# A change to a kernel

A Trainium2 kernel in raw Bass. Each change is traced through the code before it is run; then its result is given, and at the end why.

## The inputs

From the reference program:

~~~python
D_MODEL = 1024
BATCH = 1
SEQ = 512
DEPTH = 2
GRID_W = 64
CTX_LEN = 256
HEAD_DIM = 64
BRANCH_W = 256
N_BRANCH = 4
A_Q_HEADS = 4
A_KV_HEADS = 2
D_Q_HEADS = 4
D_KV_HEADS = 2
FNET_GROUPS = 4
SGU_GROUPS = 4
GROUP_W = 64
CHUNK = 128
Q_BLOCK = 128
WINDOW = 128
ROPE_BASE = 10000.0
EPS = 1e-6
KV_W = 128
IN_SIZES = (BRANCH_W, KV_W, KV_W, BRANCH_W,
            BRANCH_W, KV_W, KV_W, BRANCH_W,
            BRANCH_W, BRANCH_W,
            BRANCH_W, BRANCH_W, BRANCH_W)
IN_W = 9 * BRANCH_W + 4 * KV_W
CHUNK_2 = 64
ROPE_THETA = 10000.0
NORM_EPS = 1e-6
F32 = jnp.float32
SSM_HEAD_DIM = 64
SSM_HEADS = D_MODEL // SSM_HEAD_DIM
SSM_INNER = SSM_HEADS * SSM_HEAD_DIM
SSM_STATE = 128
SSM_GROUPS = 2
CONV_WIDTH = 4
SSM_CONV_CH = SSM_INNER + 2 * SSM_GROUPS * SSM_STATE
DIFF_HEAD_DIM = 64
DIFF_HEADS = D_MODEL // (2 * DIFF_HEAD_DIM)
DIFF_WIDTH = DIFF_HEADS * 2 * DIFF_HEAD_DIM
EVEN_SIZES = (SSM_INNER, SSM_CONV_CH, SSM_HEADS, DIFF_WIDTH, DIFF_WIDTH, DIFF_WIDTH)
def setup_inputs(seed=0):
    out = dict(first_inputs(seed))
    for name, value in second_inputs(seed + 1).items():
        if name != "x":
            out[name + "_2"] = value
    return out
def setup_inputs(seed=0):
    import zlib
    import numpy as np
    out = dict(_drawn_inputs(seed))
    spreads = {}
    factors = {'ctx': 3.239,
     'norm_w': 6.703,
     'qn_a': 8.0,
     'kn_a': 8.0,
     'qn_d': 8.0,
     'kn_d': 8.0,
     'sink_d': 8.0,
     'b_sp': 8.0,
     'b_merge': 8.0,
     'norm_mix_2': 20.873,
     'ev_conv_b_2': 58.688,
     'ev_d_skip_2': 200.0,
     'ev_gate_norm_2': 64.0,
     'ev_subln_2': 64.0,
     'od_lam_re_2': 64.0,
     'od_lam_im_2': 37.272,
     'od_log_step_2': 42.32,
     'od_b_re_2': 54.544,
     'od_b_im_2': 54.12,
     'od_c_re_2': 53.008,
     'od_c_im_2': 54.224,
     'od_d_skip_2': 64.0,
     'od_b_glu_2': 200.0,
     'od_q_norm_2': 200.0,
     'od_kv_norm_2': 200.0,
     'norm_ffn_2': 34.674,
     'norm_final_2': 186.497,
     'ev_lambdas_2': 3.704}
    for name, (base, spread) in spreads.items():
        noise = np.random.default_rng([zlib.crc32(name.encode()), seed]).standard_normal(out[name].shape)
        drawn = base * np.exp(spread * noise) if base else spread * noise
        out[name] = jnp.asarray(drawn.astype(out[name].dtype))
    for name, factor in factors.items():
        out[name] = (out[name] * factor).astype(out[name].dtype)
    return out
~~~

## The kernel

This version passes the check below. Parts that the changes do not touch are left out, as marked.

~~~python
import concourse.bass as bass
from concourse import mybir
from contextlib import ExitStack
import numpy as np
F32 = mybir.dt.float32
I32 = mybir.dt.int32
ACT = mybir.ActivationFunctionType
ALU = mybir.AluOpType
AX = mybir.AxisListType
P = 128
D = 1024
KD = D // P
SEQ = 512
CTX = 256
TOK = SEQ + CTX
XT_TILES = SEQ // P
TILES = TOK // P
# ... lines 18 to 21 left out
BANK = 512
# ... lines 23 to 39 left out
        self.at, self.n = {}, 0
# ... lines 41 to 89 left out
    units = [(b, t, h) for b in range(2) for t in range(XT_TILES) for h in range(4)]
# ... lines 91 to 93 left out
def unit_keys(b, t):
    if t >= XT_TILES:
        lo, hi = 0, 0
    elif b == 0:
        lo, hi = 0, XT_TILES
    else:
        lo, hi = max(0, t - 1), min(XT_TILES, t + 2)
    return lo * P, (hi - lo) * P, list(range(lo, hi)) + list(range(XT_TILES, TILES))
UNITS0 = [0, len(attention_units(0)), len(attention_units(0)) + len(attention_units(1))]
def build(nc, xt, ctxt, cvec, pack1, w_fnet, w_ada, w_in, w_br, w_merge, w_out,
          pos, pack2, s5_bc, ev_w_in, ev_w_out, od_w_in, w_glu, w_uq, w_ukv, od_w_out, ffn_gate, ffn_up, ffn_down, out):
    ctx = ExitStack()
    with ctx:
        def sem(name):
            return ctx.enter_context(nc.semaphore(name))
        arena = ctx.enter_context(nc.sbuf_tensor("arena", [P, 53120], F32))
        psum = ctx.enter_context(nc.psum_tensor("psum", [P, 8 * BANK], F32))
        where = [0]
        def take(*shape, at=None):
            n = int(np.prod(shape))
            start = where[0] if at is None else at
            if at is None:
                where[0] += n
            assert start + n <= 53120, (start, n)
            ap = arena[:, start:start + n]
            if len(shape) > 1:
                names = "abcd"[:len(shape)]
                ap = ap.rearrange(f"p ({' '.join(names)}) -> p {' '.join(names)}",
                                  **{x: s for x, s in zip(names[1:], shape[1:])})
            return ap
# ... lines 124 to 130 left out
        cols = take(64)
# ... lines 132 to 147 left out
        gate = take(4, 2, TOK)
        vv_at = where[0]
        vv = take(2, TILES, P)
        bf = take(TILES, PANEL)
        cv = take(TILES, PANEL)
        scr = where[0]
        sq = take(3, TOK, at=scr)
# ... lines 155 to 162 stand in the diff
        where[0] = scr + 9 * TOK
        sgu = t1
        pk2_at = vv_at
        pk2 = take(PACK2.n, at=pk2_at)
        assert PACK2.n <= scr - vv_at
# ... lines 168 to 176 left out
        B = scr + 6 * TOK
# ... lines 178 to 189 left out
        dtx, dte, dtt, dta, dec, ddt = (take(SEQ, at=scr + n * SEQ) for n in range(6))
        prev = take(3, D, at=B)
        bcs, tm, em = (take(2, SEQ, at=scr + n * 1024) for n in range(3))
# ... lines 193 to 195 left out
        cosd, sind = take(SEQ, at=scr), take(SEQ, at=scr + SEQ)
        raw2 = take(2, SEQ, at=scr + 1024)
        ang, cnt, swp = (take(SEQ, at=scr + 2048 + n * SEQ) for n in range(3))
        posi = take(SEQ, at=B)
        pr2 = take(2, 2, SEQ, at=scr)
        pr2T = take(2, SEQ, at=scr + 2048)
        dg2 = take(2, 2, P, at=scr + 3072)
        lamw = take(128, at=B + 512)
        hid = take(KF, SEQ, at=A)
        sg = take(2, SEQ, at=scr)
# ... lines 206 to 219 left out
        WT = take(S5G, P, at=scr)
# ... lines 221 to 225 left out
        ysb = take(S5J, S5G, 16, at=scr)
# ... lines 227 to 231 left out
        ident, ones = c1("ident"), c1("ones")
        ident2, ones2 = c2("ident"), c2("ones")
# ... lines 234 to 242 left out
        act_order, dve_order, pool_order = sem("act_order"), sem("dve_order"), sem("pool_order")
        silu_ready = sem("silu_ready")
        squared, summed = sem("squared"), sem("summed")
        var_ready, std_ready = sem("var_ready"), sem("std_ready")
        scaled = sem("scaled")
# ... lines 248 to 254 stand in the diff
        sgu_done = sem("sgu_done")
        gate_sig, merge_used, merge_added = sem("gate_sig"), sem("merge_used"), sem("merge_added")
# ... lines 257 to 274 left out
        roped = sem("roped")
        swapped = sem("swapped")
# ... lines 277 to 283 stand in the diff
        mixed2 = sem("mixed2")
        sub_squared = sem("sub_squared")
# ... lines 286 to 302 left out
        qm_roped = sem("qm_roped")
        qm_swapped = sem("qm_swapped")
# ... lines 305 to 311 stand in the diff
        mixed3 = sem("mixed3")
        odout_added = sem("odout_added")
# ... lines 314 to 329 left out
        maxed2 = sem("maxed2")
        maxed3 = sem("maxed3")
# ... lines 332 to 357 left out
        def _(sp):
# ... lines 359 to 468 left out
        def _(pe):
# ... lines 470 to 499 left out
            def win(l):
# ... lines 501 to 504 left out
                for n, (p, kind, m, _) in enumerate(jobs):
# ... lines 506 to 525 left out
            def qk_norm(l):
                for b in range(2):
# ... lines 528 to 531 left out
                    for t in range(3):
                        if l == 0 or t == 2:
                            last = mm(psum[:, 3 * BANK + t * CTX:3 * BANK + (t + 1) * CTX], c1("block_ones"),
# ... lines 535 to 541 left out
            def attention(l):
                units = attention_units(l)
                base = UNITS0[l]
                def scores(u):
                    b, t, h = units[u]
                    first, n_x, _ = unit_keys(b, t)
                    if u >= 2:
                        pe.wait_ge(exped, base + u - 1)
                    r = 64 * (h // 2)
                    q = qk[r:r + 64, 3 * b + h % 2, t * P:(t + 1) * P]
                    o = (u % 2) * 2 * BANK
                    if n_x:
# ... lines 554 to 579 stand in the diff
                        scores(u)
                    if 0 <= u - 1 < len(units):
# ... lines 582 to 587 stand in the diff
                        last = mm(psum[:, 7 * BANK + (2 * pr + c) * P:7 * BANK + (2 * pr + c + 1) * P], c1(m), wf[:, l, pr, :],
                                  start=True, stop=True)
                last.then_inc(fnet_w, 1)
                cs_x = c1("cs_x", XT_TILES, 2, SEQ)
                cs_c = c1("cs_ctx", 2, 2 * CTX)
# ... lines 593 to 604 left out
                for pr in range(2):
# ... lines 606 to 609 left out
                    if l == 0:
                        for c in range(2):
                            last = mm(psum[:, o + BANK:o + BANK + CTX], wfc[:, pr, c, :], ff[:, pr, c, SEQ:TOK],
# ... lines 613 to 623 left out
            def merge(l):
                q0 = PANEL0[f"merge{l}"]
                width = TOK if l == 0 else SEQ
                def turn(i, first):
                    pe.wait_ge(br_loaded, i * 16 + 64 * l + 16)
                    for r in range(4):
                        s = turn_ready(q0 + r, i * 2)
                        w = slot_view(s, KD, PANEL)
                        for m in range(2):
# ... lines 633 to 641 left out
                            for k in range(2):
                                lw = brs[:, 2 * r + k, m * P:(m + 1) * P]
                                last = mm(psum[:, o + 2 * BANK:o + 3 * BANK], lw, gate[:, r, k, 0:SEQ], start=k == 0, stop=k == 1)
                                if l == 0:
                                    last = mm(psum[:, o + 3 * BANK:o + 3 * BANK + CTX], lw, gate[:, r, k, SEQ:TOK],
# ... lines 647 to 738 left out
            def ssd_heads():
# ... lines 740 to 744 left out
                def outputs(h):
                    pe.wait_ge(head_mixed, h + 1)
                    t, r = h // 2, 64 * (h % 2)
                    if t >= 4 and h % 2 == 0:
                        pe.wait_ge(y_used, t - 3)
                    for c in range(NCH):
                        o = (t % 4) * BANK + c * P
                        last = mm(psum[r:r + 64, o:o + P], xdt[:, c, h * 64:(h + 1) * 64], em[:, h % 2, c * P:(c + 1) * P],
                                  start=True, stop=c == 0)
                        if c:
                            last = mm(psum[r:r + 64, o:o + P], prev[:, c - 1, h * 64:(h + 1) * 64], cd[:, h % 2, c * P:(c + 1) * P],
                                      start=False, stop=True)
                    last.then_inc(y_summed, 1)
                for h in range(SSM_HEADS + 1):
                    if h < SSM_HEADS:
                        decay(h)
                    if h >= 1:
                        outputs(h - 1)
# ... lines 763 to 791 left out
            def diff_attention():
                units = [(h, i) for h in range(8) for i in range(4)]
                def scores(u):
                    h, i = units[u]
                    if u >= 2:
                        pe.wait_ge(p2_ready, u - 1)
# ... lines 798 to 800 left out
                        r = slice(64 * a, 64 * a + 64)
                        last = mm(psum[:, o:o + n], qk2[r, h, i * P:(i + 1) * P], qk2[r, 8 + h, 0:n], start=True, stop=True)
# ... lines 803 to 815 stand in the diff
                    pe.wait_ge(p2T_ready, u + 1)
                    if u >= 2:
                        pe.wait_ge(o2_used, u - 1)
# ... lines 819 to 821 left out
                    last.then_inc(mixed2, 1)
# ... lines 823 to 829 left out
            def subln():
# ... lines 831 to 921 left out
            def s5_outputs():
# ... lines 923 to 932 left out
                for t in range(4):
                    for j in range(S5J):
                        last = nc.tensor.transpose(psum[:, (4 + t) * BANK + j * S5K:(4 + t) * BANK + (j + 1) * S5K],
                                                   ysb[0:64, j, 8 * t:8 * t + 8, :].rearrange("p g h -> p (g h)"), ident2[0:64, 0:64])
                    last.then_inc(y_turned, 1)
            def od_low():
                q0 = PANEL0["od_low"]
# ... lines 940 to 969 left out
            def mla():
                units = [(h, i) for h in range(MLAH) for i in range(4)]
                def scores(u):
                    h, i = units[u]
                    if u >= 2:
                        pe.wait_ge(p3_ready, u - 1)
                    n = (i + 1) * P
                    mm(psum[:, (u % 2) * BANK:(u % 2) * BANK + n], qm[0:96, h, i * P:(i + 1) * P], km[0:96, h, 0:n], start=True, stop=True)\
# ... lines 978 to 989 stand in the diff
                    pe.wait_ge(p3T_ready, u + 1)
                    if u >= 2:
                        pe.wait_ge(o3_used, u - 1)
# ... lines 993 to 995 left out
                    last.then_inc(mixed3, 1)
# ... lines 997 to 1020 left out
            for stage in (lambda: norm("mix0", SEQ), ev_zx, ssd_prep, ssd_states, ssd_heads, lambda: norm("gate", SEQ), ev_qkv,
                          diff_attention, subln, ev_out, lambda: norm("ffn0", SEQ), lambda: ffn_up_(0), lambda: ffn_down_(0),
                          lambda: norm("mix1", SEQ), od_in, s5_weights, s5_states, s5_outputs, lambda: norm("q", SEQ),
                          lambda: norm("kv", SEQ), od_low, mla, glu, od_out_, lambda: norm("ffn1", SEQ), lambda: ffn_up_(1),
# ... lines 1025 to 1028 left out
        def _(act):
# ... lines 1030 to 1049 left out
            def win(l):
                for n, (p, kind, m, e) in enumerate(win_jobs(l)):
# ... lines 1052 to 1056 left out
                    if kind == "z":
                        br = {2: 0, 5: 1, 7: 2, 10: 3}[p]
                        last = f(gate[:, br, m, 0:width], psum[:, b:b + width], ACT.Silu)
# ... lines 1060 to 1064 left out
            def qk_norm(l):
                for b in range(2):
# ... lines 1067 to 1074 left out
                    lo = 3 * SEQ if l == 0 else 3 * SEQ + 2 * CTX
# ... lines 1076 to 1079 left out
            def attention(l):
                units = attention_units(l)
                base = UNITS0[l]
                def exps(u):
                    b, t, h = units[u]
                    n_x = unit_keys(b, t)[1]
# ... lines 1086 to 1109 stand in the diff
                for pr in range(2):
                    act.wait_ge(dft_time, 2 * l + pr + 1)
                    last = f(ff[:, pr, :, 0:SEQ], psum[:, 2 * pr * BANK:2 * (pr + 1) * BANK].rearrange("p (c n) -> p c n", c=2), ACT.Copy)
                    if l == 0:
                        last = f(ff[:, pr, :, SEQ:TOK], psum[:, (4 + pr) * BANK:(5 + pr) * BANK].rearrange("p (c n) -> p c n", c=2), ACT.Copy)
# ... lines 1115 to 1155 left out
            def ssd_prep():
# ... lines 1157 to 1160 left out
                order(f(e, e, ACT.Exp, scale=-1.0))
                f(cols[0:16, 0:1], c2("a_log")[0:16, :], ACT.Exp)
# ... lines 1163 to 1167 left out
                f(cb.rearrange("p g n -> p (g n)"), psum[:, 0:2 * BANK], ACT.Copy)
                f(btok.rearrange("p c g n -> p (c g n)"), psum[:, 2 * BANK:4 * BANK], ACT.Copy)
            def ssd_heads():
                def rows(h):
# ... lines 1172 to 1174 left out
                    f(bcs[:, h % 2, :], psum[:, (6 + h % 2) * BANK:(7 + h % 2) * BANK], ACT.Copy).then_inc(decay_copied, 1)
# ... lines 1176 to 1190 left out
            def sin_cos(sin, cos):
                order(f(cos, ang, ACT.Abs))
                f(sin, ang, ACT.Sin)
                f(cos, cos, ACT.Sin, scale=-1.0, bias=c2("half_pi")).then_inc(sin_ready, 1)
            def ev_qkv():
# ... lines 1196 to 1199 left out
                for n in range(16):
# ... lines 1201 to 1203 left out
                    f(raw2[:, n % 2, :], psum[:, (n % 4) * BANK:(n % 4 + 1) * BANK], ACT.Copy).then_inc(raw_ready, 1)
                for n in range(16):
                    act.wait_ge(gemm_done, JOB0["ev_v"] + n + 1)
                    t, p = n % 4, n // 4
                    f(vd[:, t, p * PANEL:(p + 1) * PANEL], psum[:, t * BANK:t * BANK + PANEL], ACT.Copy).then_inc(v_ready, 1)
            def soft2(streams, scale, scored_max, turned_s, mixed_s, p_sem, pT_sem):
                units = [(h, i) for h in range(8) for i in range(4)]
                def exps(u):
                    i = units[u][1]
                    n = (i + 1) * P
                    act.wait_ge(scored_max, u + 1)
                    if u >= 2:
                        act.wait_ge(turned_s, u - 1)
                    for a in range(streams):
                        o = (streams * (u % 2) + a) * BANK
                        c = 2 * (u % 2) + a
                        last = f(pr2[:, u % 2, a, 0:n], psum[:, o:o + n], ACT.Exp, bias=cols[:, c:c + 1], scale=scale,
                                 accum_out=cols[:, 4 + c:5 + c])
                    last.then_inc(p_sem, 1)
                def copy(u):
                    n = (units[u][1] + 1) * P
                    act.wait_ge(turned_s, u + 1)
                    if u >= 2:
                        act.wait_ge(mixed_s, u - 1)
                    f(pr2T[:, u % 2, 0:n], psum[:, (4 + u % 2) * BANK:(4 + u % 2) * BANK + n], ACT.Copy).then_inc(pT_sem, 1)
                for u in range(len(units) + 1):
                    if u < len(units):
                        exps(u)
                    if u >= 1:
                        copy(u - 1)
            def subln():
# ... lines 1235 to 1251 left out
            def od_in():
# ... lines 1253 to 1261 left out
                f(s5v[:, 6, :], s5v[:, 6, :], ACT.Sin, scale=-1.0, bias=c2("half_pi")).then_inc(s5_phase, 1)
                for n in range(10):
                    act.wait_ge(gemm_done, JOB0["od_in"] + n + 1)
                    src = psum[:, (n % 8) * BANK:(n % 8 + 1) * BANK]
                    if n < 4:
                        f(uT[:, n, :].rearrange("p (j k) -> p j k", j=S5J), src.rearrange("p (k j) -> p j k", j=S5J), ACT.Copy).then_inc(od_ready, 1)
                    elif n < 7:
                        f(cq[:, n - 4, :], src, ACT.Copy).then_inc(od_ready, 1)
                    elif n < 9:
                        f(ckv[:, n - 7, :], src, ACT.Copy).then_inc(od_ready, 1)
                    else:
                        f(kr[64:96, :], psum[64:96, BANK:2 * BANK], ACT.Copy).then_inc(od_ready, 1)
# ... lines 1274 to 1283 left out
            def s5_outputs():
                for q in range(8):
                    act.wait_ge(s5_out, q + 1)
                    f(ysb[0:64, :, 4 * q:4 * q + 4, :].rearrange("p j g h -> p g j h"),
                      psum[0:64, (q % 4) * BANK:(q % 4 + 1) * BANK].rearrange("p (g j h) -> p g j h", g=4, j=S5J), ACT.Copy).then_inc(ysb_ready, 1)
# ... lines 1289 to 1291 left out
            def od_low():
                for h in range(MLAH):
                    act.wait_ge(gemm_done, JOB0["od_low"] + h + 1)
                    f(qm[0:96, h, :], psum[0:96, (h % 4) * BANK:(h % 4 + 1) * BANK], ACT.Copy).then_inc(qm_raw, 1)
                for n in range(12):
                    act.wait_ge(gemm_done, JOB0["od_low"] + 8 + n + 1)
                    src = psum[:, (n % 4) * BANK:(n % 4 + 1) * BANK]
                    if n < 8:
                        f(km[0:64, n, :], src[0:64, :], ACT.Copy).then_inc(kv_ready, 1)
                    else:
                        f(vm[:, n - 8, :], src, ACT.Copy).then_inc(kv_ready, 1)
# ... lines 1303 to 1317 left out
        def _(dve):
# ... lines 1319 to 1330 left out
            def norm(name, width, dim):
# ... lines 1332 to 1334 left out
                v.tensor_scalar(rs[:, 0:width], psum[:, 0:width], 1.0 / dim, EPS, ALU.mult, ALU.add).then_inc(var_ready, 1)
                dve.wait_ge(std_ready, n + 1)
                order(v.reciprocal(rs[:, 0:width], rs[:, 0:width]))
            def scale(l):
# ... lines 1339 to 1343 left out
            def win(l):
                for n, (p, kind, m, e) in enumerate(win_jobs(l)):
# ... lines 1346 to 1354 left out
                    elif kind == "vt":
                        last = v.tensor_copy(vv[:, br, m, :], psum[:, b:b + P])
# ... lines 1357 to 1359 left out
            def qk_norm(l):
# ... lines 1361 to 1364 left out
                for b in range(2):
                    n = 2 * l + b
                    dve.wait_ge(qk_summed, n + 1)
                    lo = 0 if l == 0 else 2 * CTX
                    v.tensor_scalar(rs[:, 0:3 * SEQ], psum[:, 0:3 * SEQ], 1.0 / 64, EPS, ALU.mult, ALU.add)
                    v.tensor_scalar(rs[:, 3 * SEQ + lo:3 * TOK], psum[:, 3 * SEQ + lo:3 * TOK], 1.0 / 64, EPS,
                                    ALU.mult, ALU.add).then_inc(qk_var, 1)
                    dve.wait_ge(qk_std, n + 1)
                    v.reciprocal(rs[:, 0:3 * SEQ], rs[:, 0:3 * SEQ])
                    order(v.reciprocal(rs[:, 3 * SEQ + lo:3 * TOK], rs[:, 3 * SEQ + lo:3 * TOK]))
# ... lines 1375 to 1387 left out
                    order(v.tensor_tensor(qx, qx, t_x, ALU.add))
            def attention(l):
                units = attention_units(l)
                base = UNITS0[l]
                def maxes(u):
                    b, t, h = units[u]
                    first, n_x, blocks = unit_keys(b, t)
                    n = n_x + CTX
                    o = (u % 2) * 2 * BANK + BANK - n_x
                    dve.wait_ge(scored, base + u + 1)
                    if b == 1 and t < XT_TILES:
                        for j, blk in enumerate(blocks):
                            if blk < XT_TILES and blk != t:
                                s = psum[:, o + j * P:o + (j + 1) * P]
                                order(v.tensor_tensor(s, s, c1("mask_prev" if blk < t else "mask_next"), ALU.add))
                    top = cols[:, 12 + u % 2:13 + u % 2]
                    order(v.tensor_reduce(top, psum[:, o:o + n], AX.X, ALU.max))
                    if b == 1:
# ... lines 1406 to 1434 stand in the diff
                    dve.wait_ge(dft_done, 2 * l + pr + 1)
                    g = gate[:, 2, pr, 0:width]
                    v.tensor_tensor(g, psum[:, 2 * pr * BANK:2 * pr * BANK + width], g, ALU.mult)
            def spatial(l):
                tiles = TILES if l == 0 else XT_TILES
                for pr in range(2):
# ... lines 1441 to 1444 left out
                    order(v.tensor_tensor(w.rearrange("p (m c) -> p m c", m=tiles),
                                          psum[:, o:o + tiles * P].rearrange("p (m c) -> p m c", m=tiles), b, ALU.add))
                    order(v.tensor_tensor(w, w, U[:, pr, 0:tiles * P], ALU.mult))
                    g = gate[:, 3, pr, 0:tiles * P]
                    order(v.tensor_tensor(g, w, g, ALU.mult))
            def merge(l):
                width = TOK if l == 0 else SEQ
                def turn(i):
                    for r in range(4):
                        for m in range(2):
# ... lines 1455 to 1460 left out
                            else:
# ... lines 1462 to 1465 left out
                                v.tensor_tensor(acc, acc, tmp[:, m, 0:width], ALU.add).then_inc(merge_added, 1)
                with dve.Fori(0, 4) as i:
                    turn(i)
            def wout(l):
                with dve.Fori(0, 2) as i:
                    for n in range(4):
                        dve.wait_ge(gemm_done, i * 4 + (JOB0[f"wout{l}"] + n + 1))
                        for a, (lo, hi) in enumerate(((0, SEQ), (SEQ, TOK))):
# ... lines 1474 to 1477 left out
                            last = v.scalar_tensor_tensor(out=x, in0=psum[:, o + lo:o + hi],
                                                          scalar=ada[:, l, 2, bass.ds(i * 4 + n, 1), a:a + 1].rearrange("p o n -> p (o n)"),
                                                          in1=x, op0=ALU.mult, op1=ALU.add)
                        last.then_inc(wout_added, 1)
            for l in range(DEPTH):
                norm(f"l{l}", TOK, D)
                scale(l)
# ... lines 1485 to 1532 left out
            def ssd_prep():
# ... lines 1534 to 1543 left out
                v.tensor_tensor(dlx[r], dlast[r].unsqueeze(2).broadcast_to([16, NCH, 16]),
                                ident2[r, 0:16].unsqueeze(1).broadcast_to([16, NCH, 16]), ALU.mult).then_inc(dt_ready, 1)
# ... lines 1546 to 1555 left out
            def ssd_states():
                for c in range(3):
# ... lines 1558 to 1561 left out
                    else:
# ... lines 1563 to 1565 left out
                        order(v.tensor_tensor(prev[:, c, :], prev[:, c, :], src, ALU.add))
            def ssd_heads():
                tri = c2("tri").unsqueeze(1).broadcast_to([P, NCH, P])
                ch = lambda a: a.rearrange("p (c t) -> p c t", c=NCH)
                def mask(h):
# ... lines 1571 to 1573 left out
                    v.tensor_tensor(ch(tm[:, h % 2, :]), ch(bcs[:, h % 2, :]), tri, ALU.add).then_inc(masked, 1)
# ... lines 1575 to 1581 left out
                def outputs(t):
                    dve.wait_ge(y_summed, 2 * t + 2)
                    order(v.scalar_tensor_tensor(out=xbc[:, t, :], in0=xbc[:, t, :], scalar=c2("d_skip")[:, t:t + 1],
                                                 in1=psum[:, (t % 4) * BANK:(t % 4 + 1) * BANK], op0=ALU.mult, op1=ALU.add))
                    v.tensor_tensor(xbc[:, t, :], xbc[:, t, :], zg[:, t, :], ALU.mult).then_inc(y_used, 1)
                for h in range(SSM_HEADS + 2):
# ... lines 1588 to 1591 left out
                    if h >= 3 and h % 2 == 1:
                        outputs((h - 3) // 2)
            def ev_qkv():
                l4 = c2("lambdas", 2, 2, 64)
                order(v.tensor_tensor(dg2.rearrange("p a b c -> p (a b c)")[:, 0:128].rearrange("p (a c) -> p a c", a=2), l4[:, :, 0, :], l4[:, :, 1, :], ALU.mult))
                v.tensor_reduce(lamw[:, 0:2], dg2.rearrange("p a b c -> p (a b c)")[:, 0:128].rearrange("p (a c) -> p a c", a=2), AX.X, ALU.add).then_inc(lam_dot, 1)
# ... lines 1598 to 1600 left out
                order(v.tensor_tensor(lamw[:, 4:5], lamw[:, 3:4], lamw[:, 2:3], ALU.subtract))
                order(v.tensor_scalar(lamw[:, 5:6], lamw[:, 4:5], -LAM_INIT, None, ALU.add))
                order(v.tensor_scalar(sind, sind, c2("sign32"), None, ALU.mult))
                for n in range(16):
                    dve.wait_ge(raw_ready, n + 1)
                    v.tensor_tensor(qk2[:, n, :], raw2[:, n % 2, :], cosd, ALU.mult)
                    dve.wait_ge(swapped, n + 1)
# ... lines 1608 to 1614 stand in the diff
                    n, b = (i + 1) * P, streams * (u % 2) * BANK
                    dve.wait_ge(scored_s, u + 1)
                    s = psum[:, b:b + streams * BANK].rearrange("p (a n) -> p a n", a=streams)
                    order(v.memset(s[0:64, :, n - 64:n], NEG))
# ... lines 1619 to 1635 stand in the diff
                    o, t = (6 + u % 2) * BANK, slice(i * P, (i + 1) * P)
                    if streams == 2:
                        v.tensor_copy(qk2[:, h, t], psum[:, o:o + P]).then_inc(used_s, 1)
                    else:
                        r = slice(64 * (h % 2), 64 * (h % 2) + 64)
                        v.tensor_copy(yd[r, h // 2, t], psum[r, o:o + P]).then_inc(used_s, 1)
                for u in range(len(units) + 2):
# ... lines 1643 to 1649 stand in the diff
                r = vd.rearrange("p c n -> p (c n)")
                dve.wait_ge(sub_summed, 8)
                v.tensor_scalar(r, psum[:, :], 1.0 / P, EPS, ALU.mult, ALU.add).then_inc(sub_var, 1)
                order(v.tensor_scalar(cols[:, 16:17], c2("subln"), 1.0 - LAM_INIT, None, ALU.mult))
                dve.wait_ge(sub_std, 1)
                order(v.reciprocal(r, r))
                for h in range(8):
                    v.scalar_tensor_tensor(out=qk2[:, h, :], in0=qk2[:, h, :], scalar=cols[:, 16:17], in1=r[:, h * SEQ:(h + 1) * SEQ],
                                           op0=ALU.mult, op1=ALU.mult)
            def residual(stage, per, jobs, banks, signal, base, iters, done_of):
                with dve.Fori(0, iters) as i:
                    for n in range(banks):
                        dve.wait_ge(gemm_done, i * per + (JOB0[stage] + done_of(n)))
                        x = xT[:, bass.ds(i * banks + n, 1), 0:SEQ].rearrange("p o n -> p (o n)")
                        v.tensor_tensor(x, psum[:, n * BANK:(n + 1) * BANK], x, ALU.add).then_inc(signal, 1)
# ... lines 1665 to 1673 left out
            def od_in():
# ... lines 1675 to 1687 left out
                order(ts(S(10), S(8), -1.0, None, ALU.add))
                order(tt(S(11), c2("lam_re"), c2("lam_re"), ALU.mult))
                order(tt(S(12), c2("lam_im"), c2("lam_im"), ALU.mult))
                order(tt(S(11), S(11), S(12), ALU.add))
                order(v.reciprocal(S(11), S(11)))
                order(tt(S(12), S(10), c2("lam_re"), ALU.mult))
                order(tt(S(13), S(9), c2("lam_im"), ALU.mult))
                order(tt(S(12), S(12), S(13), ALU.add))
# ... lines 1696 to 1704 left out
                order(ts(cols[:, 20:21], c2("sgn_c"), -1.0, None, ALU.mult))
                order(ts(sbc[:, 1], sbc[:, 1], c2("sgn_c"), None, ALU.mult))
                order(ts(sbc[:, 2], sbc[:, 2], cols[:, 20:21], None, ALU.mult))
                def turn_by(re_out, im_out, re, im, c, s, ns):
                    order(tt(tw[:, 0], re, wide(c), ALU.mult))
                    order(tt(tw[:, 1], im, wide(s), ALU.mult))
                    tt(re_out, tw[:, 0], tw[:, 1], ALU.add).then_inc(dve_order, 1)
# ... lines 1712 to 1731 left out
                for _ in range(3):
# ... lines 1733 to 1736 left out
                while n < S5K:
# ... lines 1738 to 1740 left out
                    for out_, a, b, op in ((ct, 18, 19, ALU.subtract), (st, 19, 18, ALU.add)):
# ... lines 1742 to 1751 left out
                order(tt(kr[r], kr[r], tw.rearrange("p a g h -> p (a g h)")[r, 0:SEQ], ALU.add))
# ... lines 1753 to 1757 left out
            def s5_states():
# ... lines 1759 to 1765 left out
                v.tensor_tensor_scan(flat(s_in), flat(r8), flat(zz), 0.0, ALU.mult, ALU.add).then_inc(s5_rot_ready, 1)
# ... lines 1767 to 1769 left out
                order(tt(zz[:, :, 1:S5K], s_in[:, :, 0:S5K - 1], z2[:, :, 0:S5K - 1], ALU.add))
                order(v.memset(zz[:, :, 0:1], 0.0))
            def s5_outputs():
                for t in range(4):
                    dve.wait_ge(y_turned, t + 1)
                    v.scalar_tensor_tensor(out=yg[:, t, :], in0=uT[:, t, :], scalar=c2("s5_skip")[:, t:t + 1],
                                           in1=psum[:, (4 + t) * BANK:(5 + t) * BANK], op0=ALU.mult, op1=ALU.add).then_inc(s5_skipped, 1)
            def od_low():
                r = slice(0, 96)
                for h in range(MLAH):
# ... lines 1780 to 1782 left out
                    v.tensor_tensor(qm[r, h, :], qm[r, h, :], swp[r], ALU.add).then_inc(qm_roped, 1)
# ... lines 1784 to 1788 left out
                    steps = lambda x: x.rearrange("p (j k) -> p j k", j=S5J)
                    v.tensor_tensor(yc[:, m, :].rearrange("p (k j) -> p j k", j=S5J), steps(yg[:, m, :]), steps(uT[:, m, :]), ALU.mult)
# ... lines 1791 to 1803 stand in the diff
                          lambda: normed("final", hT, xT, KD, D, col("norm_final", 0))):
                stage()
                stage_end("dve", dve)
        @block.gpsimd
        def _(pool):
# ... lines 1809 to 1811 left out
            for l in range(DEPTH):
                for _ in range(8):
# ... lines 1814 to 1853 left out
def tables1(i):
# ... lines 1855 to 1861 left out
    c2, s2 = dft(CTX)
    cs_x = np.stack([cx, sx], 1) / np.sqrt(SEQ)
    cs_c = np.stack([c2, s2], 1) / np.sqrt(CTX)
# ... lines 1865 to 1955 left out
~~~

## The check

Each version is built for the chip and then run in the instruction-level simulator with its race detector on. The run must end, and the outputs must be finite and agree with the reference within bounds. A version can fail by a data race, a semaphore race, a deadlock, NaN or inf, wrong values, a read of memory that it has not written, or a refusal by the build. The simulator fills memory that was never written with NaN and refuses most reads of bytes that still belong to an earlier tile.

## Change 1, to the kernel above

~~~diff
--- before.py
+++ after.py
@@ -155,8 +155,8 @@
         rs = take(3 * TOK, at=scr + 3 * TOK)
         t1 = take(3, TOK, at=scr + 6 * TOK)
         prob = take(2, TOK, at=scr)
-        probT = take(2, TOK, at=scr + 2 * TOK)
-        diag = take(2, P, at=scr + 4 * TOK)
+        probT = take(2, 2 * BANK, at=scr + 2 * TOK)
+        otok = take(2, 2 * P, at=scr + 2 * TOK + 4 * BANK)
         ff = take(2, 2, TOK, at=scr)
         gs = take(2, TOK, at=scr)
         tmp = take(2, TOK, at=scr + 2 * TOK)
@@ -248,7 +248,7 @@
         win_free = {"act": sem("win_free_act"), "dve": sem("win_free_dve")}
         qk_squared, qk_summed, qk_var, qk_std = sem("qk_squared"), sem("qk_summed"), sem("qk_var"), sem("qk_std")
         qk_scaled, qk_swapped = sem("qk_scaled"), sem("qk_swapped")
-        scored, maxed, exped, diag_ready = sem("scored"), sem("maxed"), sem("exped"), sem("diag_ready")
+        scored, maxed, exped, o_scaled = sem("scored"), sem("maxed"), sem("exped"), sem("o_scaled")
         turned, turned_copied, mixed, gated = sem("turned"), sem("turned_copied"), sem("mixed"), sem("gated")
         fnet_w, fnet_w_copied = sem("fnet_w"), sem("fnet_w_copied")
         dft_time, dft_copied, dft_done = sem("dft_time"), sem("dft_copied"), sem("dft_done")
@@ -277,7 +277,7 @@
         v_ready = sem("v_ready")
         p2_ready = sem("p2_ready")
         scored2 = sem("scored2")
-        diag2_ready = sem("diag2_ready")
+        p2_weighted = sem("p2_weighted")
         p2T_ready = sem("p2T_ready")
         turned2 = sem("turned2")
         o2_used = sem("o2_used")
@@ -305,7 +305,7 @@
         kv_ready = sem("kv_ready")
         p3_ready = sem("p3_ready")
         scored3 = sem("scored3")
-        diag3_ready = sem("diag3_ready")
+        p3_weighted = sem("p3_weighted")
         p3T_ready = sem("p3T_ready")
         turned3 = sem("turned3")
         o3_used = sem("o3_used")
@@ -554,26 +554,33 @@
                         mm(psum[:, o + BANK - n_x:o + BANK], q, qk[r:r + 64, 3 * b + 2, first:first + n_x], start=True, stop=True)
                     mm(psum[:, o + BANK:o + BANK + CTX], q, qk[r:r + 64, 3 * b + 2, SEQ:TOK], start=True, stop=True)\
                         .then_inc(scored, 1)
+                def turn_output(g):
+                    pe.wait_ge(o_scaled, base + 4 * g + 4)
+                    for m in range(2):
+                        last = nc.tensor.transpose(psum[:, 5 * BANK + CTX + m * P:5 * BANK + CTX + (m + 1) * P],
+                                                   otok[:, g % 2, m * P:(m + 1) * P], ident)
+                    return last
                 def turn(u):
                     b, t, h = units[u]
-                    blocks = unit_keys(b, t)[2]
-                    pe.wait_ge(diag_ready, base + u + 1)
+                    pe.wait_ge(exped, base + u + 1)
                     if u >= 1:
-                        pe.wait_ge(turned_copied, base + u)
-                    for j in range(len(blocks)):
-                        last = mm(psum[:, 4 * BANK + j * P:4 * BANK + (j + 1) * P], prob[:, u % 2, j * P:(j + 1) * P],
-                                  diag[:, u % 2, :], start=True, stop=True)
+                        pe.wait_ge(turned_copied, base + l + u)
+                    if u >= 6 and u % 4 == 2:
+                        turn_output((u - 6) // 4)
+                    for j in range(len(unit_keys(b, t)[2])):
+                        last = nc.tensor.transpose(psum[:, 4 * BANK + j * P:4 * BANK + (j + 1) * P],
+                                                   prob[:, u % 2, j * P:(j + 1) * P], ident)
                     last.then_inc(turned, 1)
                 def mix(u):
                     b, t, h = units[u]
                     blocks = unit_keys(b, t)[2]
-                    pe.wait_ge(turned_copied, base + u + 1)
+                    pe.wait_ge(turned_copied, base + l + u + 1)
                     if u >= 2:
-                        pe.wait_ge(gated, base + u - 1)
-                    r, o = 64 * (h % 2), (6 + u % 2) * BANK
+                        pe.wait_ge(o_scaled, base + u - 1)
+                    o = (6 + u % 2) * BANK
                     for j, blk in enumerate(blocks):
-                        last = mm(psum[r:r + 64, o:o + P], vv[:, b, blk, 64 * (h // 2):64 * (h // 2) + 64],
-                                  probT[:, u % 2, j * P:(j + 1) * P], start=j == 0, stop=j == len(blocks) - 1)
+                        last = mm(psum[:, o:o + 64], probT[:, u % 2, j * P:(j + 1) * P],
+                                  vv[:, b, blk, 64 * (h // 2):64 * (h // 2) + 64], start=j == 0, stop=j == len(blocks) - 1)
                     last.then_inc(mixed, 1)
                 for u in range(len(units) + 2):
                     if u < len(units):
@@ -582,6 +589,8 @@
                         turn(u - 1)
                     if u >= 2:
                         mix(u - 2)
+                pe.wait_ge(turned_copied, base + l + len(units))
+                turn_output(len(units) // 4 - 1).then_inc(turned, 1)
             def fourier(l):
                 for pr in range(2):
                     for c, m in enumerate(("cos_c", "nsin_c")):
@@ -803,13 +812,12 @@
                     last.then_inc(scored2, 1)
                 def turn(u):
                     h, i = units[u]
-                    pe.wait_ge(diag2_ready, u + 1)
+                    pe.wait_ge(p2_weighted, u + 1)
                     if u >= 2:
                         pe.wait_ge(p2T_ready, u - 1)
                     for j in range(i + 1):
                         o = (4 + u % 2) * BANK + j * P
-                        for a in range(2):
-                            last = mm(psum[:, o:o + P], pr2[:, u % 2, a, j * P:(j + 1) * P], dg2[:, u % 2, a, :], start=a == 0, stop=a == 1)
+                        last = nc.tensor.transpose(psum[:, o:o + P], pr2[:, u % 2, 0, j * P:(j + 1) * P], ident2)
                     last.then_inc(turned2, 1)
                 def mix(u):
                     h, i = units[u]
@@ -978,12 +986,12 @@
                         .then_inc(scored3, 1)
                 def turn(u):
                     h, i = units[u]
-                    pe.wait_ge(diag3_ready, u + 1)
+                    pe.wait_ge(p3_weighted, u + 1)
                     if u >= 2:
                         pe.wait_ge(p3T_ready, u - 1)
                     for j in range(i + 1):
                         o = (4 + u % 2) * BANK + j * P
-                        last = mm(psum[:, o:o + P], pr2[:, u % 2, 0, j * P:(j + 1) * P], dg2[:, u % 2, 0, :], start=True, stop=True)
+                        last = nc.tensor.transpose(psum[:, o:o + P], pr2[:, u % 2, 0, j * P:(j + 1) * P], ident2)
                     last.then_inc(turned3, 1)
                 def mix(u):
                     h, i = units[u]
@@ -1086,24 +1094,33 @@
                     n = n_x + CTX
                     act.wait_ge(maxed, base + u + 1)
                     if u >= 2:
-                        act.wait_ge(turned, base + u - 1)
+                        act.wait_ge(turned, base + l + u - 1)
                     if b == 1:
                         f(cols[:, 8 + u % 2:9 + u % 2], c1("sink")[:, 4 * l + h:4 * l + h + 1], ACT.Exp, bias=cols[:, u % 2:u % 2 + 1])
                     o = (u % 2) * 2 * BANK + BANK - n_x
                     f(prob[:, u % 2, 0:n], psum[:, o:o + n], ACT.Exp, bias=cols[:, u % 2:u % 2 + 1], scale=0.125,
                       accum_out=cols[:, 4 + u % 2:5 + u % 2]).then_inc(exped, 1)
+                def copy_output(u):
+                    return f(probT[:, u % 2, TOK:2 * BANK], psum[:, 5 * BANK + CTX:6 * BANK], ACT.Copy)
                 def copy(u):
                     b, t, h = units[u]
                     n = unit_keys(b, t)[1] + CTX
-                    act.wait_ge(turned, base + u + 1)
+                    act.wait_ge(turned, base + l + u + 1)
                     if u >= 2:
                         act.wait_ge(mixed, base + u - 1)
+                    if u >= 6 and u % 4 == 2:
+                        if u >= 10:
+                            act.wait_ge(gated, base // 4 + (u - 10) // 4 + 1)
+                        copy_output(u)
                     f(probT[:, u % 2, 0:n], psum[:, 4 * BANK:4 * BANK + n], ACT.Copy).then_inc(turned_copied, 1)
                 for u in range(len(units) + 1):
                     if u < len(units):
                         exps(u)
                     if u >= 1:
                         copy(u - 1)
+                act.wait_ge(turned, base + l + len(units) + 1)
+                act.wait_ge(gated, base // 4 + len(units) // 4 - 1)
+                copy_output(len(units)).then_inc(turned_copied, 1)
             def fourier(l):
                 act.wait_ge(fnet_w, l + 1)
                 f(wfc.rearrange("p a b c -> p (a b c)"), psum[:, 7 * BANK:8 * BANK], ACT.Copy).then_inc(fnet_w_copied, 1)
@@ -1406,29 +1423,33 @@
                         order(v.scalar_tensor_tensor(out=top, in0=top, scalar=0.125, in1=c1("sink")[:, 4 * l + h:4 * l + h + 1],
                                                      op0=ALU.mult, op1=ALU.max))
                     v.tensor_scalar(cols[:, u % 2:u % 2 + 1], top, -1.0 if b == 1 else -0.125, None, ALU.mult).then_inc(maxed, 1)
-                def diags(u):
+                def totals(u):
                     b, t, h = units[u]
                     total = cols[:, 4 + u % 2:5 + u % 2]
                     dve.wait_ge(exped, base + u + 1)
                     if b == 1:
                         order(v.tensor_tensor(total, total, cols[:, 8 + u % 2:9 + u % 2], ALU.add))
-                    order(v.reciprocal(total, total))
-                    if u >= 2:
-                        dve.wait_ge(turned, base + u - 1)
-                    v.tensor_scalar(diag[:, u % 2, :], ident, total, None, ALU.mult).then_inc(diag_ready, 1)
-                def gates(u):
+                    v.reciprocal(cols[:, 24 + u % 4:25 + u % 4], total)
+                def outputs(u):
                     b, t, h = units[u]
                     dve.wait_ge(mixed, base + u + 1)
-                    r = 64 * (h % 2)
-                    g = gate[r:r + 64, b, h // 2, t * P:(t + 1) * P]
-                    v.tensor_tensor(g, psum[r:r + 64, (6 + u % 2) * BANK:(6 + u % 2) * BANK + P], g, ALU.mult).then_inc(gated, 1)
+                    v.tensor_scalar(otok[:, (u // 4) % 2, h * 64:(h + 1) * 64], psum[:, (6 + u % 2) * BANK:(6 + u % 2) * BANK + 64],
+                                    cols[:, 24 + u % 4:25 + u % 4], None, ALU.mult).then_inc(o_scaled, 1)
+                def gates(g, u):
+                    b, t, _ = units[4 * g]
+                    dve.wait_ge(turned_copied, base + l + u + 1)
+                    z = gate[:, b, :, t * P:(t + 1) * P]
+                    v.tensor_tensor(z, z, probT[:, u % 2, TOK:2 * BANK].rearrange("p (m q) -> p m q", m=2), ALU.mult).then_inc(gated, 1)
                 for u in range(len(units) + 2):
                     if u < len(units):
                         maxes(u)
                     if 0 <= u - 1 < len(units):
-                        diags(u - 1)
+                        totals(u - 1)
                     if u >= 2:
-                        gates(u - 2)
+                        outputs(u - 2)
+                        if u - 2 >= 6 and u % 4 == 0:
+                            gates((u - 8) // 4, u - 2)
+                gates(len(units) // 4 - 1, len(units))
             def fourier(l):
                 width = TOK if l == 0 else SEQ
                 for pr in range(2):
@@ -1608,7 +1629,7 @@
                     order(v.tensor_tensor(swp, psum[:, (4 + n % 2) * BANK:(5 + n % 2) * BANK], sind, ALU.mult))
                     v.tensor_tensor(qk2[:, n, :], qk2[:, n, :], swp, ALU.add).then_inc(roped, 1)
                     dve.wait_ge(roped, n + 1)
-            def soft2(streams, scale, scored_s, max_s, p_s, diag_s, turned_s, mixed_s, used_s):
+            def soft2(streams, scale, scored_s, max_s, p_s, weight_s, turned_s, mixed_s, used_s):
                 units = [(h, i) for h in range(8) for i in range(4)]
                 def maxes(u):
                     i = units[u][1]
@@ -1619,17 +1640,18 @@
                     c = cols[:, 2 * (u % 2):2 * (u % 2) + streams]
                     order(v.tensor_reduce(c, s[:, :, 0:n], AX.X, ALU.max))
                     v.tensor_scalar(c, c, -scale, None, ALU.mult).then_inc(max_s, 1)
-                def diags(u):
+                def weights(u):
+                    n = (units[u][1] + 1) * P
                     c = cols[:, 4 + 2 * (u % 2):4 + 2 * (u % 2) + streams]
                     dve.wait_ge(p_s, u + 1)
                     order(v.reciprocal(c, c))
+                    p = pr2[:, u % 2, :, 0:n]
                     if streams == 2:
-                        order(v.tensor_tensor(c[:, 1:2], c[:, 1:2], lamw[:, 5:6], ALU.mult))
-                    if u >= 2:
-                        dve.wait_ge(turned_s, u - 1)
-                    for a in range(streams):
-                        last = v.tensor_scalar(dg2[:, u % 2, a, :], ident2, c[:, a:a + 1], None, ALU.mult)
-                    last.then_inc(diag_s, 1)
+                        order(v.tensor_scalar(p[:, 1], p[:, 1], c[:, 1:2], lamw[:, 5:6], ALU.mult, ALU.mult))
+                        v.scalar_tensor_tensor(out=p[:, 0], in0=p[:, 0], scalar=c[:, 0:1], in1=p[:, 1], op0=ALU.mult, op1=ALU.add)\
+                            .then_inc(weight_s, 1)
+                    else:
+                        v.tensor_scalar(p[:, 0], p[:, 0], c[:, 0:1], None, ALU.mult).then_inc(weight_s, 1)
                 def outputs(u):
                     h, i = units[u]
                     dve.wait_ge(mixed_s, u + 1)
@@ -1643,7 +1665,7 @@
                     if u < len(units):
                         maxes(u)
                     if 0 <= u - 1 < len(units):
-                        diags(u - 1)
+                        weights(u - 1)
                     if u >= 2:
                         outputs(u - 2)
             def subln():
@@ -1791,13 +1813,13 @@
             col = lambda name, i: lambda k: c2(name)[:, i * KD + k:i * KD + k + 1]
             for stage in (lambda: normed("mix0", hT, xT, KD, D, col("norm_mix", 0)), ev_zx, ssd_prep, ssd_states, ssd_heads,
                           lambda: normed("gate", xbc, xbc, KD, D, col("gate_norm", 0)), ev_qkv,
-                          lambda: soft2(2, 0.125, scored2, maxed2, p2_ready, diag2_ready, turned2, mixed2, o2_used), subln,
+                          lambda: soft2(2, 0.125, scored2, maxed2, p2_ready, p2_weighted, turned2, mixed2, o2_used), subln,
                           lambda: residual("ev_out", 4, 2, 2, evout_added, 0, 4, lambda n: 2 + n + 1),
                           lambda: normed("ffn0", hT, xT, KD, D, col("norm_ffn", 0)), lambda: ffn_up_(0),
                           lambda: residual("down0", 4, 2, 2, down_added, 0, 4, lambda n: 2 * n + 2),
                           lambda: normed("mix1", hT, xT, KD, D, col("norm_mix", 1)), od_in, s5_weights, s5_states, s5_outputs,
                           lambda: normed("q", cq, cq, 3, 384, col("q_norm", 0)), lambda: normed("kv", ckv, ckv, 2, 256, col("kv_norm", 0)),
-                          od_low, lambda: soft2(1, 96 ** -0.5, scored3, maxed3, p3_ready, diag3_ready, turned3, mixed3, o3_used),
+                          od_low, lambda: soft2(1, 96 ** -0.5, scored3, maxed3, p3_ready, p3_weighted, turned3, mixed3, o3_used),
                           glu, lambda: residual("od_out", 4, 4, 4, odout_added, 0, 2, lambda n: n + 1),
                           lambda: normed("ffn1", hT, xT, KD, D, col("norm_ffn", 1)), lambda: ffn_up_(1),
                           lambda: residual("down1", 4, 2, 2, down_added, 0, 4, lambda n: 2 * n + 2),
~~~

### Trace

1. Hunks in order.
 - Arena: `probT` becomes `take(2, 2 * BANK)`, `diag` goes, `otok` (2 x 256) is new.
 - Semaphores: `diag_ready`, `diag2_ready` and `diag3_ready` become `o_scaled`, `p2_weighted` and `p3_weighted`.
 - PE attention: transposes replace the diagonal matmuls in banks 4-5. `turn_output` writes bank 5 columns 256-511, and `mix` yields [query, 64] in banks 6/7. There is one extra `turned` per layer.
 - PE `diff_attention` and `mla`: `turn` becomes a plain transpose of `pr2[.., 0, ..]`.
 - ACT: `copy_output` is added, the counts gain `+ l`, and there is one extra `turned_copied`.
 - DVE attention: `totals`, `outputs` and grouped `gates`, with new columns `cols[:, 24..27]`.
 - DVE `soft2`: `weights` normalises `pr2` in place. Two call sites follow the rename.

2. Space and overlap. Relative to `scr`, `prob` is 0..1536, `probT` 1536..3584, `otok` 3584..4096, and `t1` starts at 4608. So `otok` fits exactly after `probT` and stays clear of `t1`. Both sit under `rs` (2304..4608), whose last readers before attention belong to `qk_norm`. That reader stage precedes the DVE's own `otok` writes.

3. Are the layouts right? `lhsT=probT` [key, query] and `rhs=vv` [key, 64] give [query, 64]. The per-partition scalar `1/total` is then per query, as needed. `otok` column `h*64+d` transposes in half m = h//2 to partition 64*(h%2)+d. The old gate used the same place: `r = 64 * (h % 2)` and `h // 2`. The view `gate[:, b, :, t*P:...]` is [P, 2, P], matching the `(m q)` view. The printed 32 units have h innermost. The context units for layer 0 are in left-out lines, so their order is not visible.

4. Counts. If layer 0 has 48 units (context lines unseen), base is 0, then 48.
 - `turned` gets 48 from `turn` plus 1 final. Layer 1 begins at 49 = base + l.
 - `turned_copied` behaves likewise.
 - `gated`: DVE iterations 8, 12, ..., 48 give g = 0..10, and the trailing call gives g = 11, so 12 = 48 // 4. With 32 units the loop gives g = 0..6 and the tail gives 7.
 These agree with the `base // 4` offsets.

5. Can the group handoff deadlock? At u=6, PE `turn(6)` waits `o_scaled >= 4`, that is `outputs(3)`. This follows `mix(3)`, which PE issued in iteration 5. ACT `copy(6)` waits turned 7 and mixed 5, and both are available. DVE iteration 8 runs `gates(0, 6)` and waits turned_copied 7. ACT `copy(10)` waits gated 1. At the end PE waits turned_copied 48 and o_scaled 48. ACT then waits turned 49 and gated 11, and DVE waits turned_copied 49. Every wait looks back to issued work, so no cycle appears.

6. Bank 5 and buffer reuse. `turn(u)` first waits `turned_copied, base + l + u`, so ACT has left bank 5 before `turn_output` writes it. The increment sits on a later transpose, and the Trainium skill's TensorE page says matmuls finish in program order. `copy_output` uses slot 0 every time, and its rewrite at u=10 waits for gate 0. `otok` group g is rewritten by `outputs(4g+8)`, which waits for a `mixed` later than PE's `turn(4g+6)`. These hold.

7. The end of attention against fourier. `ff` covers 0..3072, including the final gate's read at 2304..2560, and ACT does not itself wait for the last `gated`. The printed PE `fourier` starts by writing bank 7 with no wait. Whatever separated that from the old bank-7 reader is in a left-out line, so nothing can be concluded here.

8. `soft2`. `order(v.reciprocal(c, c))`, then an ordered `tensor_scalar` of stream 1, then the `scalar_tensor_tensor` reading both. All dependencies wait. Two fp32 pointer scalars share a dtype. ACT rewrites the `pr2` slot only after `turned_s`, so removing the DVE's own wait on `turned_s` is covered by `p_s`. `lamw[:, 5:6]` is written with `order` in `ev_qkv`. The pass through `ident2` is legal.

9. The new columns. `totals(u)` ends in `v.reciprocal(cols[:, 24 + u % 4:25 + u % 4], total)` with neither `order` nor an increment. `outputs(u)` reads that column as a pointer scalar. Does anything establish completion in between? For u=0: `totals(0)` is in iteration 1, and iteration 2 runs `maxes(2)`, whose `order(v.tensor_reduce(...))` waits for a later instruction of the same FIFO engine. `outputs(0)` follows that, so it is covered. For u=20 the `maxes(22)` of iteration 22 does the same.

10. Last unit, u=47. Iteration 48 has no `maxes`. `totals(47)` orders the sink add first, then issues the bare reciprocal to column 27. Next come `outputs(46)` (incrementing o_scaled to 47) and `gates(10, 46)`. Iteration 49 has neither `maxes` nor `totals`, and `outputs(47)` waits only `mixed >= 48`. Could that wait imply the reciprocal? `mix(47)` waits turned_copied 48 and `o_scaled >= 46`. The latter is `outputs(45)`, issued in iteration 47, before the reciprocal. turned_copied 48 comes from `turn(47)` and exped 48, neither of which needs the reciprocal. `gates(10, 46)` waits turned_copied 47, also independent. No path exists. Layer 1 repeats this with its own last unit.

11. Does that matter on one engine? The Trainium skill's VectorE page says the DRAIN does not make a same-engine read-after-write safe and names the stale per-partition scalar. It adds that one intervening DVE op removed the staleness on silicon, so values may survive here. The check, however, looks for ordering. The surrounding code waits on its own engine even for reuse of `swp` (`dve.wait_ge(roped, n + 1)`), and the removed version had `order(v.reciprocal(total, total))`. The dropped `order` therefore leaves the pair unordered.

12. Weighing. Layout, counts, handoffs and `soft2` hold. The forecast is a race report on `cols[:, 27:28]`, between the last unit's reciprocal in `totals` and its `tensor_scalar` in `outputs`. It is present on every schedule, since no semaphore chain joins them. The doubt is whether the detector credits the intervening Vector instructions. If it does, the version would likely pass, subject to the unseen boundary before fourier.

Verdict before the run: it fails with a data race (chance of passing: 30 in 100).

### Result

The version failed with a data race.

~~~text
RaceCondition: Single-core race (core 0)
READ(arena) without proper synchronization with prior op WRITE(arena) which is DVE instruction #343, but this READ is only synchronized with DVE instructions through #342.
Prior Instruction I-9495 : DVE Reciprocal wait:S[dve_order]>=132 out=[dt.float32@arena_set+18603:[[53120, 128], [1, 1]]] in=[dt.float32@arena_set+18581:[[53120, 128], [1, 1]]] 
Current Instruction I-9501 : DVE TensorScalarPtr wait:S[mixed]>=48 out=[dt.float32@arena_set+49444:[[53120, 128], [1, 64]]] in=[dt.float32@psum_set+3584:[[4096, 128], [1, 64]], dt.float32@arena_set+18603:[[53120, 128], [1, 1]]] op0=AluOpType.mult reverse0=False op1=AluOpType.bypass reverse1=False apply_transpose=False is_tensor_scalar_addr=False is_scalar_tensor_tensor=False is_tensor_tensor_scan=False negate_second_output=False  update:S[o_scaled]++1
~~~

## Trying a fix

Step 10 found this fault: DVE instruction #343 is the last unit's `v.reciprocal` in `totals`, the reader I-9501 is `outputs(47)`, and its wait is `mixed` >= 48. The repair must make the column's write complete first, by putting that reciprocal inside `order`.

~~~diff
--- before.py
+++ after.py
@@ -1430,5 +1430,5 @@
                     if b == 1:
                         order(v.tensor_tensor(total, total, cols[:, 8 + u % 2:9 + u % 2], ALU.add))
-                    v.reciprocal(cols[:, 24 + u % 4:25 + u % 4], total)
+                    order(v.reciprocal(cols[:, 24 + u % 4:25 + u % 4], total))
                 def outputs(u):
                     b, t, h = units[u]
~~~

`order` makes the DVE wait for the reciprocal before it reaches `outputs`, for the last unit of both layers, as the removed `diags` did. It touches none of the counts that cross engines. The message came at unit 47, so the handoff of `probT` to `ff`, layer 1 and `soft2` are still untested. The printed waits hold there; the left-out boundary before `fourier` is the main doubt. Chance of passing: 82 in 100.

The patched version passed the check.

The patched version passed, so the `order` that `totals` regained closes the reported race, and the handoff to `fourier`, layer 1 and `soft2` also satisfy the check; nothing ran on a chip. The patch cures the fault and keeps the whole change. Its cost is that the DVE waits for the reciprocal in every unit, where the trace worked through units 0 and 20 and found both covered by a later `maxes`. Unit 46 has no such `maxes`; it is covered by the ordered sink add in `totals(47)`. The body of `order` is in left-out lines, so the try rests on it; the wait on `dve_order` in the message fits the reading given. No other printed place needs mending.

## Why change 1 failed

The deciding rule is the checker's, as its message states it: a read needs synchronization with its writer even when both run on one engine. The VectorE page of the Trainium skill agrees that the DRAIN does not make such a read safe.

Before the change, `order(v.reciprocal(total, total))` protected the scalar in every unit, the last one included.

That page measured that one intervening DVE op removes the staleness. Here two stand between, `outputs(46)` and `gates(10, 46)`, so likely only the checker objects; this was not run on a chip.

The trace in hindsight. The forecast was right. Step 10 decided it, with the right unit, column and missing path.

Step 4's 48 units rested on left-out lines, and the message's wait on `mixed` supports the number. Step 10's ordered sink add needs b == 1 for the last unit, which is also unseen; the reciprocal's wait on `dve_order` fits it.

Step 12's doubt is settled: the detector gives no credit for intervening Vector instructions without a wait.

Step 2 says that `probT` and `otok` both sit under `rs`. `otok` does, but `probT` starts at 1536 and only its part from 2304 on does.

Step 7 says that nothing can be concluded before `fourier`, which is too strong for bank 7. The closing `turn_output` makes PE wait for all 48 `o_scaled`, the last of them from `outputs(47)`, the bank's last reader. The order of ACT's `ff` write after the final gate's read does rest on unseen lines; the patched version passed the check with it.

To carry over. When an ordered write in a software-pipelined loop loses its `order`, look for what then covers its reader, and run the drain iterations by hand: a wait supplied by a neighbouring stage disappears once that stage stops issuing.
